# Two-layer transformer with four attention branches and a squared-ReLU feed-forward

A Trainium2 kernel in Tile, and a series of changes to it. Each change is traced through the code, then its result is given.

Each of two layers projects normalised activations, runs four attention branches, mixes their gated lifts, and applies an out projection and a feed-forward with squared ReLU. `WeightStream` loads 268 weight blocks in plan order through three `raw` slots, and the scalar and vector engines split each block into a rounded `whi` and a remainder `wlo`, three slots each; the last block goes to `last_pool`. `mm3` forms a product from three matmuls into PSUM. Attention is emitted by the generator `side_stream`, which `tick` and `ensure` step between the projections' matmuls. Tile derives all waits, and a new tile of a tag whose slots are all held waits until an earlier tile's slot is released.

## The inputs

The reference program's inputs, by name, type and shape:

~~~text
x: float32 [1, 512, 1024]
positions: int32 [1, 512]
norm1_g: float32 [2, 1024]
w_in: float32 [2, 1024, 6616]
mla_q_norm_g: float32 [2, 256]
mla_w_uq: float32 [2, 256, 384]
mla_kv_norm_g: float32 [2, 128]
mla_w_ukv: float32 [2, 128, 512]
nsa_cmp_pe: float32 [2, 2, 32, 64]
nsa_cmp_w: float32 [2, 2, 2048, 64]
fox_f_bias: float32 [2, 4]
w_branch: float32 [2, 4, 256, 1024]
w_out: float32 [2, 1024, 1024]
norm2_g: float32 [2, 1024]
w_up: float32 [2, 1024, 4096]
w_down: float32 [2, 4096, 1024]
final_g: float32 [1024]
~~~

## The kernel

This version passes the check below. Parts that the changes do not touch are left out, as marked.

~~~python
from contextlib import ExitStack
import concourse.bass as bass
import concourse.tile as tile
from concourse import mybir
from concourse._compat import with_exitstack
from concourse.masks import make_identity
F32 = mybir.dt.float32
F32R = mybir.dt.float32r
BF16 = mybir.dt.bfloat16
I32 = mybir.dt.int32
AF = mybir.ActivationFunctionType
ALU = mybir.AluOpType
AX = mybir.AxisListType
P = 128
SEQ = 512
NT = SEQ // P
DM = 1024
KD = DM // P
DFF = 4096
DEPTH = 2
EPS = 1e-6
NEG = -1e30
TAKEN = -3e38
N_KEEP = 128
MLA, NSA, FOX, DSA = 0, 1, 2, 3
LIFT_ORDER = (FOX, MLA, NSA, DSA)
LAG1, LAG2 = 2, 4
ST = 11
SCALE_ACT = True
ON_POOL = ()
AHEAD_RAW = 3
RATES = (0.62, 0.93, 1.17, 1.32, 0.45)
SRC = {
    "c_q": (0, 256), "c_kv": (256, 128), "k_rope": (384, 32),
    "nq": (416, 256), "kc": (672, 64), "vc": (736, 64), "ks": (800, 64),
# ... lines 36 to 41 left out
BLOCKS = {
# ... lines 43 to 48 left out
BA_N = 472
KROPE0, KI0, DW0, FF0, NG0 = 384, 416, 448, 456, 460
def weight_plan():
    plan = []
    def block(layer, key, kt, n):
        for p in range(0, kt, 2):
            plan.append((layer, key, p, min(2, kt - p), n))
    for l in range(DEPTH):
        for b in ("BA", "BF"):
            block(l, (b,), KD, BA_N if b == "BA" else 512)
        block(l, ("uq",), 2, 384)
        block(l, ("ukv",), 1, 512)
        for b in ("BV", "BD", "BN"):
            block(l, (b,), KD, 512)
        for br in LIFT_ORDER:
            for half in range(2):
                block(l, ("gate", br, half), KD, 512)
                block(l, ("lift", br, half), 2, 512)
        for half in range(2):
            block(l, ("out", half), KD, 512)
        block(l, ("up", 0), KD, 512)
        block(l, ("up", 1), KD, 512)
        for c in range(4):
            if c < 3:
                block(l, ("up", 2 * c + 2), KD, 512)
            block(l, ("down", c, 0), KD, 512)
            if c < 3:
                block(l, ("up", 2 * c + 3), KD, 512)
            block(l, ("down", c, 1), KD, 512)
    return plan
class WeightStream:
    def __init__(self, nc, raw, split, wbig, ahead=2, ahead_raw=AHEAD_RAW):
        self.nc, self.raw, self.split, self.wbig = nc, raw, split, wbig
        self.plan = weight_plan()
        self.ahead, self.ahead_raw = ahead, ahead_raw
        self.pos = self.n_dma = self.n_split = 0
        self.raws, self.parts = {}, {}
    def _dma(self, j):
        _, _, _, kk, n = self.plan[j]
        t = self.raw.tile([P, 2, 512], F32, name="raw", tag="raw")
        self.nc.sync.dma_start(t[:, :kk, :n], self.wbig[j, :, :kk, :n])
        self.raws[j] = t
    def _split(self, j):
        _, _, _, kk, n = self.plan[j]
        t = self.raws.pop(j)
        pool, bufs = (self.last_pool, 1) if j == len(self.plan) - 1 else (self.split, 3)
        hi = pool.tile([P, 2, 512], F32R, name="whi", tag="whi", bufs=bufs)
        lo = pool.tile([P, 2, 512], F32R, name="wlo", tag="wlo", bufs=bufs)
        self.nc.scalar.activation(hi[:, :kk, :n], t[:, :kk, :n], AF.Copy)
        eng = self.nc.gpsimd if self.plan[j][1] in ON_POOL and self.plan[j][2] % 4 else self.nc.vector
        eng.tensor_tensor(
            lo[:, :kk, :n], t[:, :kk, :n], hi[:, :kk, :n].bitcast(F32), op=ALU.subtract)
        self.parts[j] = (hi, lo)
    def fetch(self):
        while self.n_dma < 3:
            self._dma(self.n_dma)
            self.n_dma += 1
    def prefetch(self):
        last = len(self.plan)
        while self.n_split < min(self.pos + self.ahead, last):
            while self.n_dma < min(self.n_split + self.ahead_raw, last):
                self._dma(self.n_dma)
                self.n_dma += 1
            self._split(self.n_split)
            self.n_split += 1
    def next(self, layer, key, p):
        assert self.plan[self.pos][:3] == (layer, key, p), (self.plan[self.pos], layer, key, p)
        j = self.pos
        self.pos += 1
        self.prefetch()
        return self.parts.pop(j) + self.plan[j][3:]
@with_exitstack
def kernel_body(
    ctx: ExitStack,
    tc: tile.TileContext,
# ... lines 124 to 134 left out
):
    nc = tc.nc
    act, dve, pool, pe = nc.scalar, nc.vector, nc.gpsimd, nc.tensor
    base = ctx.enter_context(tc.tile_pool(name="base", bufs=1))
    rawp = ctx.enter_context(tc.tile_pool(name="rawp", bufs=3))
    wsp = ctx.enter_context(tc.tile_pool(name="wsp", bufs=3))
    htp = ctx.enter_context(tc.tile_pool(name="htp", bufs=KD))
    small = ctx.enter_context(tc.tile_pool(name="small", bufs=8))
    psa = ctx.enter_context(tc.tile_pool(name="psa", bufs=4, space=bass.MemoryType.PSUM))
    pss = ctx.enter_context(tc.tile_pool(name="pss", bufs=2, space=bass.MemoryType.PSUM))
    pst = ctx.enter_context(tc.tile_pool(name="pst", bufs=1, space=bass.MemoryType.PSUM))
    pso = ctx.enter_context(tc.tile_pool(name="pso", bufs=1, space=bass.MemoryType.PSUM))
    dram = ctx.enter_context(tc.tile_pool(name="dram", bufs=1, space=bass.MemoryType.DRAM))
    def ps_acc():
        return psa.tile([P, 512], F32, name="acc", tag="acc")
    def ps_s():
        return pss.tile([P, 512], F32, name="S", tag="S")
    def ps_t():
        return pst.tile([P, 512], F32, name="T", tag="T")
    def ps_o():
        return pso.tile([P, 512], F32, name="O", tag="O")
    def tiny(shape, tag, bufs=8):
        return small.tile(shape, F32, name=tag, tag=tag, bufs=bufs)
    ident = base.tile([P, P], F32, name="ident")
    make_identity(nc, ident)
    mhalf = base.tile([P, NT], F32, name="mhalf")
    pool.memset(mhalf, -0.5)
    gains = base.tile([P, DEPTH, 19], F32, name="gains")
    nc.scalar.dma_start(gains, gains_in)
    ws = WeightStream(nc, rawp, wsp, wbig)
    def load_x(xp, src):
        xs = []
        for h in range(2):
            t = xp.tile([P, NT, 512], F32, name="x", tag="x")
            nc.sync.dma_start(t, src.rearrange("(m p) d -> p m d", p=P)[:, :, h * 512:(h + 1) * 512])
            xs.append(t)
        return xs
    def split_T(dst_pool, tag, srcs, scale, width=P, ps=ps_t):
        t = ps()
        for m, s in enumerate(srcs):
            pe.transpose(t[:width, m * P:(m + 1) * P], s, ident)
        hi = dst_pool.tile([P, SEQ], F32R, name=tag + "h", tag=tag)
        lo = dst_pool.tile([P, SEQ], F32R, name=tag + "l", tag=tag)
        act.activation(hi[:width], t[:width], AF.Copy, scale=scale)
        dve.scalar_tensor_tensor(lo[:width], t[:width], scale, hi[:width].bitcast(F32), ALU.mult, ALU.subtract)
        return hi, lo
    def split_ps(dst_pool, tag, t):
        hi = dst_pool.tile([P, SEQ], F32R, name=tag + "h", tag=tag)
        lo = dst_pool.tile([P, SEQ], F32R, name=tag + "l", tag=tag)
        act.activation(hi, t, AF.Copy)
        dve.tensor_tensor(lo, t, hi.bitcast(F32), ALU.subtract)
        return hi, lo
    turn = [0]
    def ht_split(srcs, scale):
        t = (ps_s, ps_t, ps_s, ps_o)[turn[0] % 4]()
        turn[0] += 1
        for m, s in enumerate(srcs):
            pe.transpose(t[:, m * P:(m + 1) * P], s, ident)
        hi = htp.tile([P, SEQ], F32R, name="hth", tag="hth")
        lo = htp.tile([P, SEQ], F32R, name="htl", tag="htl")
        last["act"] = act.activation(hi, t, AF.Copy, scale=scale).ins
        last["dve"] = dve.scalar_tensor_tensor(lo, t, scale, hi.bitcast(F32), ALU.mult, ALU.subtract).ins
        return hi, lo
    last = {}
    def norm_half(xs, h, g, ssq, junk):
        ht = [ht_split([xs[h][:, m, kk * P:(kk + 1) * P] for m in range(NT)], g[:, 4 * h + kk:4 * h + kk + 1])
              for kk in range(4)]
        with tc.issue_after(last["act"]):
            sq_half(xs, h, ssq, junk)
        return ht
    def sq_half(xs, h, ssq, junk):
        for m in range(NT):
            j = junk.tile([P, 512], F32, name="sqj", tag="sqj", bufs=2)
            act.activation(j, xs[h][:, m, :], AF.Square, accum_out=ssq[:, h, m:m + 1])
    def rsqrt_mean(ssq, n, tag):
        r = tiny([P, NT], tag, 2)
        dve.tensor_scalar(r, ssq, 1.0 / n, EPS, ALU.mult, ALU.add)
        pool.tensor_tensor(r, r, mhalf, op=ALU.pow)
        return r
    def rms(ssq, tag):
        s = tiny([P, NT], tag + "s", 2)
        dve.tensor_tensor(s, ssq[:, 0, :], ssq[:, 1, :], ALU.add)
        return rsqrt_mean(s, DM, tag)
    def mm3(o, ah, al, bh, bl, start, stop):
        pe.matmul(o, ah, bh, start=start, stop=False)
        pe.matmul(o, ah, bl, start=False, stop=False)
        return pe.matmul(o, al, bh, start=False, stop=stop).ins
    def big(layer, key, xt, evac, kt=KD, token_stationary=True, tick=None, whole=False):
        accs = [ps_acc() for _ in range(4)]
        n = None
        if whole:
            parts = [ws.next(layer, key, p) for p in range(0, kt, 2)]
            for m in range(4):
                c = slice(m * P, (m + 1) * P)
                for k in range(kt):
                    wh, wl, _, n = parts[k // 2]
                    xh, xl = xt[k]
                    mm3(accs[m][:, :n], xh[:, c], xl[:, c], wh[:, k % 2, :n], wl[:, k % 2, :n], k == 0, k == kt - 1)
                evac(m, accs[m][:, :n])
            return
        for p in range(0, kt, 2):
            wh, wl, kk, n = ws.next(layer, key, p)
            for m in range(4):
                for q in range(kk):
                    k = p + q
                    xh, xl = xt[k]
                    c = slice(m * P, (m + 1) * P)
                    if token_stationary:
                        mm3(accs[m][:, :n], xh[:, c], xl[:, c], wh[:, q, :n], wl[:, q, :n], k == 0, k == kt - 1)
                    else:
                        mm3(accs[m], wh[:, q, c], wl[:, q, c], xh, xl, k == 0, k == kt - 1)
                if tick is not None:
                    tick()
        for m in range(4):
            evac(m, accs[m][:, :n] if token_stationary else accs[m])
    def rope(view, tab, rot, heads, tmp, eng):
        shape = [P, NT, heads, rot]
        h = rot // 2
        n = NT * heads * rot
        b = tmp.tile([P, 512], F32, name="rb", tag="dup", bufs=3)[:, :n].rearrange(
            "p (m h r) -> p m h r", m=NT, h=heads)
        c = cosT[:, :, None, tab:tab + rot]
        s = sinT[:, :, None, tab:tab + rot]
        hs = [P, NT, heads, h]
        eng.tensor_tensor(b[:, :, :, :h], view[:, :, :, h:], s[:, :, :, :h].to_broadcast(hs), op=ALU.mult)
        eng.tensor_tensor(b[:, :, :, h:], view[:, :, :, :h], s[:, :, :, h:].to_broadcast(hs), op=ALU.mult)
        eng.tensor_tensor(view, view, c.to_broadcast(shape), op=ALU.mult)
        eng.tensor_tensor(view, view, b, op=ALU.add)
    def heads_of(z, c0, heads, width, off, rot):
        return z[:, :, c0:c0 + heads * width].rearrange("p m (h d) -> p m h d", h=heads)[:, :, :, off:off + rot]
    x_dram = [x_in[0], dram.tile([SEQ, DM], F32, name="xmid")]
    xpool = ExitStack()
    xp = xpool.enter_context(tc.tile_pool(name="x0", bufs=2, reuse_waits="tile"))
    xs = load_x(xp, x_dram[0])
    ws.fetch()
    ssq = tiny([P, 2, NT], "ssq", 2)
    ht = norm_half(xs, 0, gains[:, 0, 0:8], ssq, xp)
    ws.prefetch()
    ht += norm_half(xs, 1, gains[:, 0, 0:8], ssq, xp)
    later = ExitStack()
    later.enter_context(tc.issue_after(last["dve"]))
    identb = base.tile([P, P], BF16, name="identb")
    dve.tensor_copy(identb, ident)
    maskb = base.tile([P, P], BF16, name="maskb")
    pool.memset(maskb, 0.0)
    pool.affine_select(maskb, maskb, pattern=[[-1, P]], compare_op=ALU.is_ge, fill=NEG,
                       base=0, channel_multiplier=1)
    rep = base.tile([32, 4, 32], F32, name="rep")
    dve.tensor_copy(rep, ident[0:32, None, 0:32].to_broadcast([32, 4, 32]))
    cmask = base.tile([P, NT, 32], F32, name="cmask")
    pool.memset(cmask, 1.0)
    pool.affine_select(cmask, cmask, pattern=[[P, NT], [-16, 32]], compare_op=ALU.is_ge, fill=0.0,
                       base=-31, channel_multiplier=1)
    cbias = base.tile([P, NT, 32], F32, name="cbias")
    dve.tensor_scalar(cbias, cmask, 1.0, -NEG, ALU.subtract, ALU.mult)
    cst = base.tile([P, 118], F32, name="cst")
    nc.scalar.dma_start(cst, cst_in)
    inv, sgn, pat = cst[:, 0:56], cst[:, 56:112], cst[:, 112:118]
    fbias = base.tile([P, DEPTH, 4], F32, name="fbias")
    nc.scalar.dma_start(fbias, fbias_in)
    posi = base.tile([P, NT], I32, name="posi")
    nc.scalar.dma_start(posi, pos_in)
    RT = [P, NT, 56]
    posf = base.tile([P, NT], F32, name="posf")
    dve.tensor_copy(posf, posi)
    cosT = base.tile(RT, F32, name="cosT")
    sinT = base.tile(RT, F32, name="sinT")
    TWO_PI = 6.283185307179586
# ... lines 303 to 305 left out
    MAGIC = 1.5 * 2 ** 23
    HALF_PI = 1.5707963267948966
    PI_LIM = 3.1415925
    with tc.tile_pool(name="rope0", bufs=1) as rp:
        ang = rp.tile(RT, F32, name="ang")
        dve.tensor_tensor(ang, posf[:, :, None].to_broadcast(RT), inv[:, None, :].to_broadcast(RT), ALU.mult)
        for dst, quarter in ((sinT, 0.0), (cosT, 0.25)):
            t = rp.tile(RT, F32, name="t", tag="t", bufs=2)
            k = rp.tile(RT, F32, name="k", tag="k", bufs=2)
            dve.tensor_scalar(t, ang, 1.0 / TWO_PI, quarter, ALU.mult, ALU.add)
            dve.tensor_scalar(k, t, MAGIC, None, ALU.add)
            dve.tensor_scalar(k, k, MAGIC, None, ALU.subtract)
            dve.scalar_tensor_tensor(t, k, -C1, ang, ALU.mult, ALU.add)
            dve.scalar_tensor_tensor(t, k, -C2, t, ALU.mult, ALU.add)
            dve.scalar_tensor_tensor(t, k, -C3, t, ALU.mult, ALU.add)
            if quarter:
                dve.tensor_scalar(t, t, HALF_PI, None, ALU.add)
            dve.tensor_scalar(t, t, PI_LIM, -PI_LIM, ALU.min, ALU.max)
            with tc.issue_after(last["act"]):
                act.activation(dst, t, AF.Sin)
        dve.tensor_tensor(sinT, sinT, sgn[:, None, :].to_broadcast(RT), ALU.mult)
    later.close()
    for l in range(DEPTH):
        g2 = gains[:, l, 8:16]
        gq, gkv = gains[:, l, 16:18], gains[:, l, 18:19]
        r = rms(ssq, "r1")
        rhalf = tiny([P, NT], "rh", 2)
        dve.tensor_scalar(rhalf, r, 0.5, None, ALU.mult)
        xpool.close()
        attn = ExitStack()
        ap = attn.enter_context(tc.tile_pool(name=f"attn{l}", bufs=1, reuse_waits="tile"))
        def ztile(tag="z", bufs=3):
            return ap.tile([P, NT, 512], F32, name=tag, tag=tag, bufs=bufs)
        def ptile():
            return ap.tile([P, SEQ], F32, name="P", tag="P", bufs=4)
        def stk(srcs, scale, width=P):
            t = ps_t()
            transposes(t, srcs, width)
            hi = ap.tile([P, SEQ], F32R, name="sth", tag="st", bufs=ST)
            lo = ap.tile([P, SEQ], F32R, name="stl", tag="st", bufs=ST)
            act.activation(hi[:width], t[:width], AF.Copy, scale=scale)
            dve.scalar_tensor_tensor(lo[:width], t[:width], scale, hi[:width].bitcast(F32),
                                     ALU.mult, ALU.subtract)
            return hi, lo
        def transposes(t, srcs, width=P):
            for m, s in enumerate(srcs):
                pe.transpose(t[:width, m * P:(m + 1) * P], s, ident)
        def win(z, c0, w=P):
            return [z[:, m, c0:c0 + w] for m in range(NT)]
        def scores(i, q, k, bias, gate, guard):
            n = P * (i + 1)
            s = ps_s()
# ... lines 358 to 375 left out
            dve.reciprocal(rl, ls)
            if gate is None and SCALE_ACT:
                act.activation(pt[:, :n], pt[:, :n], AF.Copy, scale=rl)
            elif gate is None:
                dve.tensor_scalar(pt[:, :n], pt[:, :n], rl, None, ALU.mult)
            else:
                dve.tensor_scalar(pt[:, :n], pt[:, :n], rl, gate, ALU.mult, ALU.mult)
            return pt
        def turned(i, pt):
            n = P * (i + 1)
            t = ps_t()
            transposes(t, [pt[:, j * P:(j + 1) * P] for j in range(i + 1)])
            pT = ap.tile([P, SEQ], F32, name="PT", tag="PT", bufs=4)
            act.activation(pT[:, :n], t[:, :n], AF.Copy)
            return pT
        def attention(tiles, paths, outs, extra=None, need=None):
            units = [(i, c, 2 * pair + e) for pair in range(2) for i in range(NT)
                     for c in range(len(paths)) for e in range(2)]
            probs, turns, o = {}, {}, None
            for u in range(len(units) + LAG2):
                if u < len(units):
                    i, c, h = units[u]
                    yield from tiles(h)
                    pq, pk, _, pb, pg, guard = paths[c]
                    probs[u] = scores(i, pq(h), pk(h), pb(h), pg(i, h) if pg else None, guard)
                if 0 <= u - LAG1 < len(units):
                    turns[u - LAG1] = turned(units[u - LAG1][0], probs.pop(u - LAG1))
                if u >= LAG2:
                    if need is not None:
                        yield from wait(need)
                        need = None
                    i, c, h = units[u - LAG2]
                    pT = turns.pop(u - LAG2)
                    if i == 0 and c == 0 and h % 2 == 0:
                        o = ps_o()
                    e = h % 2
                    dst = o[64 * e:64 * e + 64, P * i:P * (i + 1)]
                    if extra is not None and c == 0:
                        extra(dst, i, h)
                    for j in range(i + 1):
                        pe.matmul(dst, paths[c][2](j, h), pT[:, j * P:(j + 1) * P],
                                  start=(j == 0 and c == 0 and extra is None),
                                  stop=(j == i and c == len(paths) - 1))
                    if i == NT - 1 and c == len(paths) - 1 and e == 1:
                        outs.append(split_ps_o(o))
                step_top()
                yield
        def split_ps_o(o):
            hi = ap.tile([P, SEQ], F32R, name="oh", tag="oT", bufs=8)
            lo = ap.tile([P, SEQ], F32R, name="ol", tag="oT", bufs=8)
            act.activation(hi, o, AF.Copy)
            dve.tensor_tensor(lo, o, hi.bitcast(F32), ALU.subtract)
            return hi, lo
        def dup(z, c0, w, n):
            t = ap.tile([P, NT, n, w], F32, name="dup", tag="dup", bufs=3)
            pool.tensor_copy(t, z[:, :, None, c0:c0 + w].to_broadcast([P, NT, n, w]))
            return [t[:, m].rearrange("p a d -> p (a d)") for m in range(NT)]
        def stk_heads(srcs, scale, w, parts, c0=0):
            t = ps_t()
            transposes(t, srcs)
            res = []
            for a in range(P // w):
                st = ap.tile([P, SEQ], F32R, name="sts", tag="st", bufs=ST)
                src = t[w * a:w * (a + 1), c0:]
                act.activation(st[0:w, c0:], src, AF.Copy, scale=scale)
                dve.scalar_tensor_tensor(st[w:2 * w, c0:], src, scale, st[0:w, c0:].bitcast(F32),
                                         ALU.mult, ALU.subtract)
                if parts == 3:
                    act.activation(st[2 * w:3 * w, c0:], src, AF.Copy, scale=scale)
                res.append(st)
            return res
        def half_rows(pair_tiles, e):
            return tuple(t[64 * e:64 * e + 64] for t in pair_tiles)
        mixed = [ap.tile([P, NT, 512], F32, name="mix", tag="mix", bufs=2) for _ in range(2)]
        marks = set()
        pace = {"rate": 0.0, "credit": 0.0}
        ranking = []
        def wait(mark):
            while mark not in marks:
                yield
        def step_top():
            if ranking:
                try:
                    next(ranking[0])
                except StopIteration:
                    ranking.pop(0)
        def tick():
            pace["credit"] += pace["rate"]
            while pace["credit"] >= 1:
                pace["credit"] -= 1
                next(side, None)
        def ensure(mark):
            for _ in range(10000):
                if mark in marks:
                    return
                next(side)
            raise RuntimeError(mark)
        def proj(key, z, n=512):
            def evac(m, ps):
                act.activation(z[:, m, :n], ps, AF.Copy, scale=r[:, m:m + 1])
            big(l, (key,), ht, evac, tick=tick)
            marks.add(key)
        def lift(br, oT):
            for half in range(2):
                accs, th = [], []
                def open_gate(m):
                    if m < NT:
                        t = ap.tile([P, 512], F32, name="th", tag="th", bufs=2)
                        act.activation(t, accs[m], AF.Tanh, scale=rhalf[:, m:m + 1])
                        th.append(t)
                big(l, ("gate", br, half), ht, lambda m, ps: accs.append(ps), tick=tick)
                open_gate(0)
                open_gate(1)
                ensure(br)
                wh, wl, kk, n = ws.next(l, ("lift", br, half), 0)
                for m in range(NT):
                    s = ps_s()
                    c = slice(m * P, (m + 1) * P)
                    for k in range(2):
                        mm3(s, oT[k][0][:, c], oT[k][1][:, c], wh[:, k, :], wl[:, k, :], k == 0, k == 1)
                    dst = mixed[half][:, m, :]
                    if br == LIFT_ORDER[0]:
                        dve.scalar_tensor_tensor(dst, th[m], 1.0, s, ALU.add, ALU.mult)
                    else:
                        dve.scalar_tensor_tensor(th[m], th[m], 1.0, s, ALU.add, ALU.mult)
                        pool.tensor_tensor(dst, dst, th[m], op=ALU.add)
                    open_gate(m + 2)
                    tick()
            marks.add(("lifted", br))
        za, zf, zq, zv = ztile(), ztile(), ztile(), ztile("zv", 1)
        kv = ap.tile([P, NT, 640], F32, name="kv", tag="kv")
        kkv = kv[:, :, :384].rearrange("p m (h d) -> p m h d", h=4)
        z_late = {}
        o_fox, o_mla, o_nsa, o_dsa = [], [], [], []
        cT, sel = [], {}
        rc = {}
        def fixed(h):
            return iter(())
        def side_stream():
            yield from wait("BA")
            sc = tiny([P, 2, NT], "mss", 1)
            for m in range(NT):
# ... lines 518 to 547 left out
            ch = ap.tile([P, SEQ], F32R, name="ch", tag="st", bufs=ST)
# ... lines 549 to 552 left out
            for w in range(2):
                t = ptile()
                dve.tensor_scalar(t, cl, pat[:, 3 * w + 1:3 * w + 2], pat[:, 3 * w + 2:3 * w + 3], ALU.mult, ALU.add)
                b = ap.tile([P, SEQ], F32R, name="fb", tag="st", bufs=ST)
# ... lines 557 to 567 left out
            ki_src = dup(za, KI0, 32, 4)
            yield from wait("BF")
            fT = {}
            for c0, sc_ in ((0, 0.125), (256, 1.0)):
# ... lines 572 to 574 left out
            def fox_bias(h):
                def f(s, i, n):
                    rows = slice(32 * h, 32 * h + 32)
                    pe.matmul(s[:, :n], fbs[0][rows, P * i:n], fbs[1][rows, :n], start=False, stop=False)
                    pe.matmul(s[:, P * i:n], identb, maskb, start=False, stop=True)
                return f
# ... lines 581 to 583 left out
            marks.add(FOX)
            yield from wait("BD")
            zd = z_late["BD"]
            rope(heads_of(zd, 256, 8, 32, 0, 8), 48, 8, 8, ap, pool)
# ... lines 588 to 590 left out
            kiT = ap.tile([P, SEQ], F32R, name="kiT", tag="st", bufs=ST)
# ... lines 592 to 598 left out
            def top_keys(i, a):
                n = P * (i + 1)
                for _ in range(N_KEEP // 8):
                    m8 = tiny([P, 8], "m8", 2)
                    dve.max(m8, a[:, :n])
                    dve.match_replace(a[:, :n], m8, a[:, :n], TAKEN)
                    yield
                b = ap.tile([P, n], BF16, name=f"sel{i}", tag=f"sel{i}")
                dve.tensor_scalar(b[:, :n], a[:, :n], -2e38, NEG, ALU.is_ge, ALU.mult)
                sel[i] = b
            for i in range(1, NT):
                n = P * (i + 1)
                a = ap.tile([P, n], F32, name=f"sc{i}", tag=f"sc{i}")
# ... lines 612 to 626 left out
            def mla_tiles(h):
                if h not in mq:
                    mq[h] = tuple(t[:96] for t in stk(win(zq, 96 * h, 96), 96 ** -0.5, 96))
                    yield
                    mk[h] = tuple(t[:96] for t in stk(win(kv, 96 * h, 96), 1.0, 96))
                    yield
# ... lines 633 to 635 left out
            marks.add(MLA)
            yield from wait("BN")
            zn = z_late["BN"]
            rope(heads_of(zn, 0, 8, 64, 0, 16), 32, 16, 8, ap, pool)
            nqT = []
            for p in range(2):
                nqT += stk_heads(win(zn, P * p), 0.125, 64, 2)
                yield
            ksT = stk(dup(zn, 256, 64, 2), 1.0)
            yield
            kwT = stk(dup(zn, 320, 64, 2), 1.0)
            yield
            pet = ap.tile([P, 2, 16], F32, name="pet", tag="pet")
            nc.sync.dma_start(pet, pe_in[l])
            def compress_weights(src):
                ts = [ap.tile([P, 8, 64], F32, name="ck", tag="st", bufs=ST) for _ in range(2)]
                for b, t in enumerate(ts):
                    nc.sync.dma_start(t, src[l, :, 8 * b:8 * b + 8])
                return [ts[i // 8][:, i % 8, :] for i in range(16)]
            ck = compress_weights(cmpk_in)
            def stack(srcs, which):
                dst = ap.tile([P, SEQ], F32, name="stack", tag="st", bufs=ST)
                d3 = dst.rearrange("p (c l) -> p c l", l=16)
                pool.memset(dst[64:128, SEQ - 16:], 0.0)
                t = ps_t()
                transposes(t, srcs)
                t3 = t.rearrange("p (c l) -> p c l", l=16)
                dve.tensor_tensor(d3[0:64], t3[0:64], pet[0:64, which, None, :].to_broadcast([64, 32, 16]), ALU.add)
                dve.tensor_tensor(d3[64:128, 0:31], t3[64:128, 1:32],
                                  pet[64:128, which, None, :].to_broadcast([64, 31, 16]), ALU.add)
                return d3
            kst = stack(dup(zn, 384, 64, 2), 0)
            yield
            s = ps_t()
            for i in range(16):
                for e in range(2):
                    pe.matmul(s[64 * e:64 * e + 64, 0:32], ck[i], kst[:, :, i], start=(i == 0), stop=(i == 15))
            kc2 = ap.tile([P, 64], F32R, name="kc2", tag="kc2")
            act.activation(kc2[:, 0:32], s[:, 0:32], AF.Copy)
            dve.tensor_tensor(kc2[:, 32:64], s[:, 0:32], kc2[:, 0:32].bitcast(F32), ALU.subtract)
            ck = compress_weights(cmpv_in)
            yield
            vst = stack(dup(zv, 384, 64, 2), 1)
            yield
            s = ps_t()
            for i in range(16):
                pe.matmul(s[0:32, 0:64], vst[:, :, i], ck[i], start=(i == 0), stop=(i == 15))
            vcn = ap.tile([32, 64], F32, name="vcn", tag="vcn")
            dve.tensor_copy(vcn, s[0:32, 0:64])
            pc = ptile()
            p4 = pc.rearrange("p (i h c) -> p i h c", i=NT, h=4)
            p3 = pc.rearrange("p (g c) -> p g c", c=32)
            full4 = [P, NT, 4, 32]
            full3 = [P, 16, 32]
            for g in range(2):
                s = ps_s()
                s4 = s.rearrange("p (i h c) -> p i h c", i=2, h=4)
                for i in range(2):
                    for h in range(4):
                        qc = nqT[h][:, P * (2 * g + i):P * (2 * g + i + 1)]
                        pe.matmul(s4[:, i, h, :], qc, kc2, start=True, stop=True)
                    yield
                pg = p4[:, 2 * g:2 * g + 2]
                cb = cbias[:, 2 * g:2 * g + 2, None, :].to_broadcast([P, 2, 4, 32])
                dve.tensor_tensor(pg, s4[:, :, :, 32:64], cb, ALU.add)
                dve.tensor_tensor(pg, pg, s4[:, :, :, 0:32], ALU.add)
            m16 = tiny([P, 16], "m16", 1)
            dve.tensor_reduce(m16, p3, axis=AX.X, op=ALU.max)
            dve.tensor_tensor(p3, p3, m16[:, :, None].to_broadcast(full3), ALU.subtract)
            act.activation(pc, pc, AF.Exp)
            yield
            s = ps_t()
            pe.matmul(s[:, 0:64], rep.rearrange("p a c -> p (a c)"), vcn, start=True, stop=True)
            vcr = ap.tile([P, 64], F32, name="vcr", tag="vcr")
            dve.tensor_copy(vcr, s[:, 0:64])
            dve.tensor_tensor(p4, p4, cmask[:, :, None, :].to_broadcast(full4), ALU.mult)
            l16 = tiny([P, 16], "l16", 1)
            dve.tensor_reduce(l16, p3, axis=AX.X, op=ALU.add)
# ... lines 714 to 716 left out
            dve.tensor_tensor(l4, l4, gs[:, :, 0:4], ALU.mult)
            dve.tensor_tensor(p3, p3, l16[:, :, None].to_broadcast(full3), ALU.mult)
            yield
            t = ps_t()
            transposes(t, [pc[:, P * i:P * (i + 1)] for i in range(NT)])
            pcT = ap.tile([P, SEQ], F32, name="pcT", tag="st", bufs=ST)
            act.activation(pcT, t, AF.Copy)
            dk_src = dup(zn, 448, 64, 2)
            yield
            def cmp_av(dst, i, h):
                rows = slice(32 * h, 32 * h + 32)
                pe.matmul(dst, vcr[rows], pcT[rows, P * i:P * (i + 1)], start=True, stop=False)
            yield from wait(("lifted", FOX))
            yield from attention(fixed, [
                (lambda h: (nqT[h],), lambda h: ksT, lambda j, h: zv[:, j, 320:384], lambda h: None,
                 lambda i, h: gs[:, i, 4 + h:5 + h], True),
                (lambda h: (nqT[h],), lambda h: kwT, lambda j, h: zv[:, j, 448:512], lambda h: None,
                 lambda i, h: gs[:, i, 8 + h:9 + h], True)], o_nsa, extra=cmp_av)
            marks.add(NSA)
            while ranking:
                step_top()
            dqT = []
# ... lines 739 to 743 left out
            def dsa_bias(h):
                def f(s, i, n):
                    pe.matmul(s[:, :n], identb, sel[i][:, :n] if i else maskb, start=False, stop=True)
                return f
            yield from wait(("lifted", MLA))
            yield from attention(fixed, [(
                lambda h: (dqT[h],), lambda h: dkT, lambda j, h: zv[:, j, 256:320], dsa_bias, None, True)], o_dsa)
            marks.add(DSA)
        side = side_stream()
        def second_projections():
            wh, wl, _, _ = ws.next(l, ("uq",), 0)
            for m in range(NT):
                c = slice(m * P, (m + 1) * P)
                s = ps_s()
                for k in range(2):
                    mm3(s[:, :384], cT[k][0][:, c], cT[k][1][:, c], wh[:, k, :384], wl[:, k, :384], k == 0, k == 1)
                act.activation(zq[:, m, :384], s[:, :384], AF.Copy, scale=rc["q"][:, m:m + 1])
            tick()
            wh, wl, _, _ = ws.next(l, ("ukv",), 0)
            for m in range(NT):
                c = slice(m * P, (m + 1) * P)
                s = ps_s()
                mm3(s, cT[2][0][:, c], cT[2][1][:, c], wh[:, 0, :], wl[:, 0, :], True, True)
                act.activation(kkv[:, m, :, 0:64], s[:, 0:256].rearrange("p (h d) -> p h d", h=4), AF.Copy,
                               scale=rc["kv"][:, m:m + 1])
                act.activation(kv[:, m, 384:640], s[:, 256:512], AF.Copy, scale=rc["kv"][:, m:m + 1])
            tick()
            rope(heads_of(zq[:, :, :384], 0, 4, 96, 64, 32), 0, 32, 4, ap, pool)
        proj("BA", za, BA_N)
        pace["rate"] = 0.5
        proj("BF", zf)
        ensure("c")
        second_projections()
        pace["rate"] = RATES[0]
        proj("BV", zv)
        pace["rate"] = RATES[1]
        z_late["BD"] = ztile()
        proj("BD", z_late["BD"])
# ... lines 782 to 794 left out
        xp = xpool.enter_context(tc.tile_pool(name=f"ffn{l}", bufs=2, reuse_waits="tile"))
# ... lines 796 to 798 left out
        for half in range(2):
            def evac(m, ps):
                dve.tensor_tensor(xs[half][:, m, :], ps, xs[half][:, m, :], ALU.add)
            big(l, ("out", half), mt, evac)
            ht += norm_half(xs, half, g2, ssq, xp)
        r2 = rms(ssq, "r2")
        dve.tensor_tensor(r2, r2, r2, ALU.mult)
        def up(b):
            res = []
            def evac(m, ps):
                t = xp.tile([P, SEQ], F32, name="relu", tag="relu", bufs=3)
                act.activation(t, ps, AF.Relu)
                a = xp.tile([P, SEQ], F32, name="sq", tag="sq", bufs=3)
                pool.tensor_tensor(a, t, t, op=ALU.mult)
                hi = xp.tile([P, SEQ], F32R, name="ah", tag="ah", bufs=16)
                lo = xp.tile([P, SEQ], F32R, name="al", tag="al", bufs=16)
                act.activation(hi, t, AF.Square)
                dve.tensor_tensor(lo, a, hi.bitcast(F32), ALU.subtract)
                res.append((hi, lo))
            big(l, ("up", b), ht, evac, token_stationary=False)
            return res
        def down(c, half, at, then=None):
            def evac(m, ps):
                dst = xs[half][:, m, :]
                dve.scalar_tensor_tensor(dst, ps, r2[:, m:m + 1], dst, ALU.mult, ALU.add)
                if then is not None:
                    then(m)
            big(l, ("down", c, half), at, evac, whole=then is not None)
        if l + 1 == DEPTH:
            ws.last_pool = xp
            fg = xp.tile([P, DM], F32, name="fg", tag="fg", bufs=1)
            nc.sync.dma_start(fg, fg_in)
            ov = out[0].rearrange("(m p) d -> m p d", p=P)
        def finish(m):
            j = xp.tile([P, 512], F32, name="sqj", tag="sqj", bufs=2)
# ... lines 834 to 838 left out
            o = xp.tile([P, 512], F32, name="o", tag="relu", bufs=3)
            act.activation(o, xs[0][:, m, :], AF.Copy, scale=rf)
            nc.scalar.dma_start(ov[m][:, 0:512], o)
            o = xp.tile([P, 512], F32, name="o", tag="relu", bufs=3)
# ... lines 843 to 868 left out
def _rope_constants(np):
    inv, sgn = [], []
    for rd in (32, 16, 8):
        v = (500000.0 ** (-np.arange(0, rd, 2, dtype=np.float64) / rd)).astype(np.float32)
        inv += [v, v]
        sgn += [-np.ones(rd // 2, np.float32), np.ones(rd // 2, np.float32)]
    row = np.concatenate(inv + sgn)
    q = np.arange(P) % 32
    pat = np.stack([q == 2, q == 3, q < 2, -1 * (q == 0), -1 * (q == 1), (q == 2) | (q == 3)], 1)
    return np.ascontiguousarray(np.concatenate([np.tile(row, (P, 1)), pat.astype(np.float32)], 1))
# ... lines 879 to 908 left out
def kernel(**inputs):
# ... lines 910 to 919 left out
    arrays = {
# ... lines 921 to 927 left out
        "cmpv": cmp_w[:, 1],
        "pe": pe,
        "fg": np.broadcast_to(inp["final_g"][None], (P, DM)),
    }
    arrays = {f"in_{k}": np.ascontiguousarray(v) for k, v in arrays.items()}
    nc = bacc.Bacc("TRN2", target_bir_lowering=False, num_devices=1)
    args = [nc.dram_tensor(k, a.shape, mybir.dt.from_np(a.dtype), kind="ExternalInput").ap()
            for k, a in arrays.items()]
    args.append(nc.dram_tensor("out_0", (1, SEQ, DM), F32, kind="ExternalOutput").ap())
    with tile.TileContext(nc) as tc:
        kernel_body(tc, *args)
    r = run_bass_kernel_spmd(nc, [arrays], core_ids=[0])
    return r.results[0]["out_0"]
~~~

## The check

Each version is built for the chip and then run in the instruction-level simulator with its race detector on. The run must end, and the outputs must be finite and agree with the reference within bounds. A version can fail by a data race (a PSUM bank conflict among them), a semaphore race, a deadlock, NaN or inf, wrong values, a read of memory that it has not written, or a refusal by the build. The simulator fills memory that was never written with NaN and refuses most reads of bytes that still belong to an earlier tile. Tile gives a tile its slot at its first write; tiles of one tag take their slots in the order in which the code first writes them, while other ready work may be reordered; a deadlock over slots is found when the kernel is built.

## Change 1, to the kernel above

This one passes the check and is taken as given; some later changes start from it.

~~~diff
--- before.py
+++ after.py
@@ -24,12 +24,12 @@
 N_KEEP = 128
 MLA, NSA, FOX, DSA = 0, 1, 2, 3
 LIFT_ORDER = (FOX, MLA, NSA, DSA)
-LAG1, LAG2 = 2, 4
-ST = 11
-SCALE_ACT = True
+LAG1, LAG2 = 2, 3
+ST = 12
+SCALE_ACT = False
 ON_POOL = ()
 AHEAD_RAW = 3
-RATES = (0.62, 0.93, 1.17, 1.32, 0.45)
+RATES = (0.7, 0.7, 1.05, 1.15, 0.6)
 SRC = {
     "c_q": (0, 256), "c_kv": (256, 128), "k_rope": (384, 32),
     "nq": (416, 256), "kc": (672, 64), "vc": (736, 64), "ks": (800, 64),
@@ -199,7 +199,7 @@
     def norm_half(xs, h, g, ssq, junk):
         ht = [ht_split([xs[h][:, m, kk * P:(kk + 1) * P] for m in range(NT)], g[:, 4 * h + kk:4 * h + kk + 1])
               for kk in range(4)]
-        with tc.issue_after(last["act"]):
+        with ExitStack():
             sq_half(xs, h, ssq, junk)
         return ht
     def sq_half(xs, h, ssq, junk):
@@ -272,7 +272,7 @@
     ws.prefetch()
     ht += norm_half(xs, 1, gains[:, 0, 0:8], ssq, xp)
     later = ExitStack()
-    later.enter_context(tc.issue_after(last["dve"]))
+    later.enter_context(ExitStack())
     identb = base.tile([P, P], BF16, name="identb")
     dve.tensor_copy(identb, ident)
     maskb = base.tile([P, P], BF16, name="maskb")
@@ -321,7 +321,7 @@
             if quarter:
                 dve.tensor_scalar(t, t, HALF_PI, None, ALU.add)
             dve.tensor_scalar(t, t, PI_LIM, -PI_LIM, ALU.min, ALU.max)
-            with tc.issue_after(last["act"]):
+            with ExitStack():
                 act.activation(dst, t, AF.Sin)
         dve.tensor_tensor(sinT, sinT, sgn[:, None, :].to_broadcast(RT), ALU.mult)
     later.close()
@@ -428,7 +428,7 @@
             return hi, lo
         def dup(z, c0, w, n):
             t = ap.tile([P, NT, n, w], F32, name="dup", tag="dup", bufs=3)
-            pool.tensor_copy(t, z[:, :, None, c0:c0 + w].to_broadcast([P, NT, n, w]))
+            dve.tensor_copy(t, z[:, :, None, c0:c0 + w].to_broadcast([P, NT, n, w]))
             return [t[:, m].rearrange("p a d -> p (a d)") for m in range(NT)]
         def stk_heads(srcs, scale, w, parts, c0=0):
             t = ps_t()
@@ -670,9 +670,10 @@
             for i in range(16):
                 for e in range(2):
                     pe.matmul(s[64 * e:64 * e + 64, 0:32], ck[i], kst[:, :, i], start=(i == 0), stop=(i == 15))
-            kc2 = ap.tile([P, 64], F32R, name="kc2", tag="kc2")
-            act.activation(kc2[:, 0:32], s[:, 0:32], AF.Copy)
-            dve.tensor_tensor(kc2[:, 32:64], s[:, 0:32], kc2[:, 0:32].bitcast(F32), ALU.subtract)
+            kch = ap.tile([P, 32], F32R, name="kch", tag="kch")
+            kcl = ap.tile([P, 32], F32R, name="kcl", tag="kcl")
+            act.activation(kch, s[:, 0:32], AF.Copy)
+            dve.tensor_tensor(kcl, s[:, 0:32], kch.bitcast(F32), ALU.subtract)
             ck = compress_weights(cmpv_in)
             yield
             vst = stack(dup(zv, 384, 64, 2), 1)
@@ -687,18 +688,15 @@
             p3 = pc.rearrange("p (g c) -> p g c", c=32)
             full4 = [P, NT, 4, 32]
             full3 = [P, 16, 32]
-            for g in range(2):
-                s = ps_s()
-                s4 = s.rearrange("p (i h c) -> p i h c", i=2, h=4)
-                for i in range(2):
-                    for h in range(4):
-                        qc = nqT[h][:, P * (2 * g + i):P * (2 * g + i + 1)]
-                        pe.matmul(s4[:, i, h, :], qc, kc2, start=True, stop=True)
-                    yield
-                pg = p4[:, 2 * g:2 * g + 2]
-                cb = cbias[:, 2 * g:2 * g + 2, None, :].to_broadcast([P, 2, 4, 32])
-                dve.tensor_tensor(pg, s4[:, :, :, 32:64], cb, ALU.add)
-                dve.tensor_tensor(pg, pg, s4[:, :, :, 0:32], ALU.add)
+            s = ps_s()
+            s3 = s.rearrange("p (g c) -> p g c", c=32)
+            for i in range(NT):
+                for h in range(4):
+                    qc = nqT[h][:, P * i:P * (i + 1)]
+                    pe.matmul(s3[:, 4 * i + h, :], qc, kch, start=True, stop=False)
+                    pe.matmul(s3[:, 4 * i + h, :], qc, kcl, start=False, stop=True)
+            dve.tensor_tensor(p4, s.rearrange("p (i h c) -> p i h c", i=NT, h=4),
+                              cbias[:, :, None, :].to_broadcast(full4), ALU.add)
             m16 = tiny([P, 16], "m16", 1)
             dve.tensor_reduce(m16, p3, axis=AX.X, op=ALU.max)
             dve.tensor_tensor(p3, p3, m16[:, :, None].to_broadcast(full3), ALU.subtract)
@@ -935,6 +933,7 @@
             for k, a in arrays.items()]
     args.append(nc.dram_tensor("out_0", (1, SEQ, DM), F32, kind="ExternalOutput").ap())
     with tile.TileContext(nc) as tc:
-        kernel_body(tc, *args)
+        with tc.manual_schedule():
+            kernel_body(tc, *args)
     r = run_bass_kernel_spmd(nc, [arrays], core_ids=[0])
     return r.results[0]["out_0"]
~~~

## Change 2, to the kernel above

~~~diff
--- before.py
+++ after.py
@@ -28,6 +28,10 @@
 ST = 11
 SCALE_ACT = True
 ON_POOL = ()
+W_AHEAD = 4
+P_BUFS = 4
+PT_BUFS = 4
+NSA_WAIT = True
 AHEAD_RAW = 3
 RATES = (0.62, 0.93, 1.17, 1.32, 0.45)
 SRC = {
@@ -77,7 +81,7 @@
             block(l, ("down", c, 1), KD, 512)
     return plan
 class WeightStream:
-    def __init__(self, nc, raw, split, wbig, ahead=2, ahead_raw=AHEAD_RAW):
+    def __init__(self, nc, raw, split, wbig, ahead=W_AHEAD, ahead_raw=AHEAD_RAW):
         self.nc, self.raw, self.split, self.wbig = nc, raw, split, wbig
         self.plan = weight_plan()
         self.ahead, self.ahead_raw = ahead, ahead_raw
@@ -99,8 +103,8 @@
         eng.tensor_tensor(
             lo[:, :kk, :n], t[:, :kk, :n], hi[:, :kk, :n].bitcast(F32), op=ALU.subtract)
         self.parts[j] = (hi, lo)
-    def fetch(self):
-        while self.n_dma < 3:
+    def fetch(self, n):
+        while self.n_dma < n:
             self._dma(self.n_dma)
             self.n_dma += 1
     def prefetch(self):
@@ -162,12 +166,15 @@
     gains = base.tile([P, DEPTH, 19], F32, name="gains")
     nc.scalar.dma_start(gains, gains_in)
     ws = WeightStream(nc, rawp, wsp, wbig)
-    def load_x(xp, src):
+    def load_x(xp, src, between=lambda h: None):
         xs = []
         for h in range(2):
             t = xp.tile([P, NT, 512], F32, name="x", tag="x")
-            nc.sync.dma_start(t, src.rearrange("(m p) d -> p m d", p=P)[:, :, h * 512:(h + 1) * 512])
+            for q in range(2):
+                c = slice(256 * q, 256 * q + 256)
+                nc.sync.dma_start(t[:, :, c], src.rearrange("(m p) d -> p m d", p=P)[:, :, 512 * h:][:, :, c])
             xs.append(t)
+            between(h)
         return xs
     def split_T(dst_pool, tag, srcs, scale, width=P, ps=ps_t):
         t = ps()
@@ -265,8 +272,7 @@
     x_dram = [x_in[0], dram.tile([SEQ, DM], F32, name="xmid")]
     xpool = ExitStack()
     xp = xpool.enter_context(tc.tile_pool(name="x0", bufs=2, reuse_waits="tile"))
-    xs = load_x(xp, x_dram[0])
-    ws.fetch()
+    xs = load_x(xp, x_dram[0], lambda h: ws.fetch(h + 1))
     ssq = tiny([P, 2, NT], "ssq", 2)
     ht = norm_half(xs, 0, gains[:, 0, 0:8], ssq, xp)
     ws.prefetch()
@@ -337,7 +343,7 @@
         def ztile(tag="z", bufs=3):
             return ap.tile([P, NT, 512], F32, name=tag, tag=tag, bufs=bufs)
         def ptile():
-            return ap.tile([P, SEQ], F32, name="P", tag="P", bufs=4)
+            return ap.tile([P, SEQ], F32, name="P", tag="P", bufs=P_BUFS)
         def stk(srcs, scale, width=P):
             t = ps_t()
             transposes(t, srcs, width)
@@ -385,7 +391,7 @@
             n = P * (i + 1)
             t = ps_t()
             transposes(t, [pt[:, j * P:(j + 1) * P] for j in range(i + 1)])
-            pT = ap.tile([P, SEQ], F32, name="PT", tag="PT", bufs=4)
+            pT = ap.tile([P, SEQ], F32, name="PT", tag="PT", bufs=PT_BUFS)
             act.activation(pT[:, :n], t[:, :n], AF.Copy)
             return pT
         def attention(tiles, paths, outs, extra=None, need=None):
@@ -726,7 +732,8 @@
             def cmp_av(dst, i, h):
                 rows = slice(32 * h, 32 * h + 32)
                 pe.matmul(dst, vcr[rows], pcT[rows, P * i:P * (i + 1)], start=True, stop=False)
-            yield from wait(("lifted", FOX))
+            if NSA_WAIT:
+                yield from wait(("lifted", FOX))
             yield from attention(fixed, [
                 (lambda h: (nqT[h],), lambda h: ksT, lambda j, h: zv[:, j, 320:384], lambda h: None,
                  lambda i, h: gs[:, i, 4 + h:5 + h], True),
@@ -809,10 +816,10 @@
                 t = xp.tile([P, SEQ], F32, name="relu", tag="relu", bufs=3)
                 act.activation(t, ps, AF.Relu)
                 a = xp.tile([P, SEQ], F32, name="sq", tag="sq", bufs=3)
-                pool.tensor_tensor(a, t, t, op=ALU.mult)
+                act.activation(a, t, AF.Square)
                 hi = xp.tile([P, SEQ], F32R, name="ah", tag="ah", bufs=16)
                 lo = xp.tile([P, SEQ], F32R, name="al", tag="al", bufs=16)
-                act.activation(hi, t, AF.Square)
+                act.activation(hi, a, AF.Copy)
                 dve.tensor_tensor(lo, a, hi.bitcast(F32), ALU.subtract)
                 res.append((hi, lo))
             big(l, ("up", b), ht, evac, token_stationary=False)
~~~

The change raises the weight split lookahead to four, loads each `x` half in two DMAs interleaved with `ws.fetch`, and squares the `up` activations on the scalar engine, among named constants. Two things are to be checked: whether the three `whi` and `wlo` slots can serve splits issued four blocks ahead, and whether the `load_x` DMAs cover both `x` tiles exactly before they are read.

`next` sets `pos` to j+1 and `prefetch` then emits splits through block j+4, while `whi` and `wlo` have 3 slots each. Split j+3 takes block j's slot, released once block j's matmuls have read it. Those matmuls need split j, which already holds its slot. Raw tile k takes the slot of raw k-3, released by split k-3. Every slot wait of these tags therefore points to a lower block. First writes of one tag keep code order while other ready work may pass them, so a waiting split does not hold back the matmuls that free its slot. The `whole` path on the last four blocks needs 264 to 266 in `wsp` and 267 in `last_pool`, which is 3 + 1 slots.

For each h and q, `load_x` reads source columns 512h + 256q onward and writes `t[:, :, c]`, 256 columns each. Four DMAs cover both tiles once, and the transposes and `Square` reads wait for them. `ws.fetch` leaves `n_dma` at 2; `prefetch` raises it to 3 before `_split(0)`.

In `up`, `hi` is a rounded copy of `a` and `lo` is `a` minus `hi`, so the pair still carries the square.

Verdict: it passes the check.

Result: the version passed the check.

## Change 3, on top of change 1

~~~diff
--- before.py
+++ after.py
@@ -28,7 +28,6 @@
 ST = 12
 SCALE_ACT = False
 ON_POOL = ()
-AHEAD_RAW = 3
 RATES = (0.7, 0.7, 1.05, 1.15, 0.6)
 SRC = {
     "c_q": (0, 256), "c_kv": (256, 128), "k_rope": (384, 32),
@@ -77,7 +76,7 @@
             block(l, ("down", c, 1), KD, 512)
     return plan
 class WeightStream:
-    def __init__(self, nc, raw, split, wbig, ahead=2, ahead_raw=AHEAD_RAW):
+    def __init__(self, nc, raw, split, wbig, ahead=2, ahead_raw=5):
         self.nc, self.raw, self.split, self.wbig = nc, raw, split, wbig
         self.plan = weight_plan()
         self.ahead, self.ahead_raw = ahead, ahead_raw
@@ -477,17 +476,14 @@
             marks.add(key)
         def lift(br, oT):
             for half in range(2):
-                accs, th = [], []
-                def open_gate(m):
-                    if m < NT:
-                        t = ap.tile([P, 512], F32, name="th", tag="th", bufs=2)
-                        act.activation(t, accs[m], AF.Tanh, scale=rhalf[:, m:m + 1])
-                        th.append(t)
-                big(l, ("gate", br, half), ht, lambda m, ps: accs.append(ps), tick=tick)
-                open_gate(0)
-                open_gate(1)
+                th = []
+                def evac(m, ps):
+                    t = ap.tile([P, 512], F32, name="th", tag="th", bufs=2)
+                    act.activation(t, ps, AF.Tanh, scale=rhalf[:, m:m + 1])
+                    th.append(t)
+                big(l, ("gate", br, half), ht, evac, tick=tick)
+                wh, wl, kk, n = ws.next(l, ("lift", br, half), 0)
                 ensure(br)
-                wh, wl, kk, n = ws.next(l, ("lift", br, half), 0)
                 for m in range(NT):
                     s = ps_s()
                     c = slice(m * P, (m + 1) * P)
@@ -499,7 +495,6 @@
                     else:
                         dve.scalar_tensor_tensor(th[m], th[m], 1.0, s, ALU.add, ALU.mult)
                         pool.tensor_tensor(dst, dst, th[m], op=ALU.add)
-                    open_gate(m + 2)
                     tick()
             marks.add(("lifted", br))
         za, zf, zq, zv = ztile(), ztile(), ztile(), ztile("zv", 1)
@@ -647,12 +642,8 @@
             yield
             pet = ap.tile([P, 2, 16], F32, name="pet", tag="pet")
             nc.sync.dma_start(pet, pe_in[l])
-            def compress_weights(src):
-                ts = [ap.tile([P, 8, 64], F32, name="ck", tag="st", bufs=ST) for _ in range(2)]
-                for b, t in enumerate(ts):
-                    nc.sync.dma_start(t, src[l, :, 8 * b:8 * b + 8])
-                return [ts[i // 8][:, i % 8, :] for i in range(16)]
-            ck = compress_weights(cmpk_in)
+            ck = rawp.tile([P, 16, 64], F32, name="raw", tag="raw")
+            nc.sync.dma_start(ck, cmpk_in[l])
             def stack(srcs, which):
                 dst = ap.tile([P, SEQ], F32, name="stack", tag="st", bufs=ST)
                 d3 = dst.rearrange("p (c l) -> p c l", l=16)
@@ -669,18 +660,19 @@
             s = ps_t()
             for i in range(16):
                 for e in range(2):
-                    pe.matmul(s[64 * e:64 * e + 64, 0:32], ck[i], kst[:, :, i], start=(i == 0), stop=(i == 15))
+                    pe.matmul(s[64 * e:64 * e + 64, 0:32], ck[:, i, :], kst[:, :, i], start=(i == 0), stop=(i == 15))
             kch = ap.tile([P, 32], F32R, name="kch", tag="kch")
             kcl = ap.tile([P, 32], F32R, name="kcl", tag="kcl")
             act.activation(kch, s[:, 0:32], AF.Copy)
             dve.tensor_tensor(kcl, s[:, 0:32], kch.bitcast(F32), ALU.subtract)
-            ck = compress_weights(cmpv_in)
+            ck = rawp.tile([P, 16, 64], F32, name="raw", tag="raw")
+            nc.sync.dma_start(ck, cmpv_in[l])
             yield
             vst = stack(dup(zv, 384, 64, 2), 1)
             yield
             s = ps_t()
             for i in range(16):
-                pe.matmul(s[0:32, 0:64], vst[:, :, i], ck[i], start=(i == 0), stop=(i == 15))
+                pe.matmul(s[0:32, 0:64], vst[:, :, i], ck[:, i, :], start=(i == 0), stop=(i == 15))
             vcn = ap.tile([32, 64], F32, name="vcn", tag="vcn")
             dve.tensor_copy(vcn, s[0:32, 0:64])
             pc = ptile()
@@ -749,23 +741,20 @@
             marks.add(DSA)
         side = side_stream()
         def second_projections():
-            wh, wl, _, _ = ws.next(l, ("uq",), 0)
+            uqh, uql, _, _ = ws.next(l, ("uq",), 0)
+            ukh, ukl, _, _ = ws.next(l, ("ukv",), 0)
             for m in range(NT):
                 c = slice(m * P, (m + 1) * P)
                 s = ps_s()
                 for k in range(2):
-                    mm3(s[:, :384], cT[k][0][:, c], cT[k][1][:, c], wh[:, k, :384], wl[:, k, :384], k == 0, k == 1)
+                    mm3(s[:, :384], cT[k][0][:, c], cT[k][1][:, c], uqh[:, k, :384], uql[:, k, :384], k == 0, k == 1)
                 act.activation(zq[:, m, :384], s[:, :384], AF.Copy, scale=rc["q"][:, m:m + 1])
-            tick()
-            wh, wl, _, _ = ws.next(l, ("ukv",), 0)
-            for m in range(NT):
-                c = slice(m * P, (m + 1) * P)
                 s = ps_s()
-                mm3(s, cT[2][0][:, c], cT[2][1][:, c], wh[:, 0, :], wl[:, 0, :], True, True)
+                mm3(s, cT[2][0][:, c], cT[2][1][:, c], ukh[:, 0, :], ukl[:, 0, :], True, True)
                 act.activation(kkv[:, m, :, 0:64], s[:, 0:256].rearrange("p (h d) -> p h d", h=4), AF.Copy,
                                scale=rc["kv"][:, m:m + 1])
                 act.activation(kv[:, m, 384:640], s[:, 256:512], AF.Copy, scale=rc["kv"][:, m:m + 1])
-            tick()
+                tick()
             rope(heads_of(zq[:, :, :384], 0, 4, 96, 64, 32), 0, 32, 4, ap, pool)
         proj("BA", za, BA_N)
         pace["rate"] = 0.5
~~~

The change sets `ahead_raw` to five, loads `ck` through the `raw` tag, writes all four `th` tiles before the lift matmuls, and takes both second-projection weights up front. Two things are to be checked: whether the three `raw` slots free in issue order for the prefetches and `ck`, and whether in `second_projections` every `whi` and `wlo` split gets a slot without waiting on matmuls emitted later.

Before split j, `prefetch` issues raw tiles through j+4 into three slots. Raw k waits for split k-3, which needs an earlier DMA and a `whi` and a `wlo` slot, so the raw loads stall while splits stand still. `ck` comes after `yield from wait("BN")`, later than `second_projections`.

In the plan `uq` is block 8 and `ukv` block 9. The first `ws.next` emits split 10, so `whi` holds blocks 8, 9 and 10. The second emits split 11, whose `hi` needs block 8's slot, read by the `uqh` matmuls of all four m, emitted afterwards. Under `tc.manual_schedule()` each engine keeps emitted order, so split 11 stands ahead of the first evacuation into `zq` on the scalar engine. The m = 0 products fill both `S` slots; m = 1 needs that evacuation. Split 11 waits for m = 1, m = 1 for the evacuation, the evacuation for split 11. Raws 11, 12 and 13 keep their slots, so raw 14 waits too.

`lift` has a second fault, four `th` writes on two slots ahead of their readers, but the code reaches it later.

Verdict: it deadlocks.

Result: the version deadlocked.

~~~text
DeadlockException: Deadlock detected!
Tile whi_644 (needed by I-646, InstActivation from kernel.py::96) is waiting for a slot of tag 'whi' (without tag= or offset=, a tile's tag is its name) of pool 'wsp' (bufs=3); all of that tag's slots are held by whi_539, whi_604, whi_638.
Tile S_662 (needed by I-663, InstMatmult from kernel.py::218) is waiting for a slot of tag 'S' (without tag= or offset=, a tile's tag is its name) of pool 'pss' (bufs=2); all of that tag's slots are held by S_648, S_656.
Tile raw_636 (needed by I-637, InstDMACopy from kernel.py::88) is waiting for a slot of tag 'raw' (without tag= or offset=, a tile's tag is its name) of pool 'rawp' (bufs=3); all of that tag's slots are held by raw_485, raw_537, raw_602.
[cut]
~~~

## Change 4, on top of change 2

~~~diff
--- before.py
+++ after.py
@@ -28,10 +28,6 @@
 ST = 11
 SCALE_ACT = True
 ON_POOL = ()
-W_AHEAD = 4
-P_BUFS = 4
-PT_BUFS = 4
-NSA_WAIT = True
 AHEAD_RAW = 3
 RATES = (0.62, 0.93, 1.17, 1.32, 0.45)
 SRC = {
@@ -81,7 +77,7 @@
             block(l, ("down", c, 1), KD, 512)
     return plan
 class WeightStream:
-    def __init__(self, nc, raw, split, wbig, ahead=W_AHEAD, ahead_raw=AHEAD_RAW):
+    def __init__(self, nc, raw, split, wbig, ahead=2, ahead_raw=AHEAD_RAW):
         self.nc, self.raw, self.split, self.wbig = nc, raw, split, wbig
         self.plan = weight_plan()
         self.ahead, self.ahead_raw = ahead, ahead_raw
@@ -343,7 +339,7 @@
         def ztile(tag="z", bufs=3):
             return ap.tile([P, NT, 512], F32, name=tag, tag=tag, bufs=bufs)
         def ptile():
-            return ap.tile([P, SEQ], F32, name="P", tag="P", bufs=P_BUFS)
+            return ap.tile([P, SEQ], F32, name="P", tag="P", bufs=4)
         def stk(srcs, scale, width=P):
             t = ps_t()
             transposes(t, srcs, width)
@@ -391,7 +387,7 @@
             n = P * (i + 1)
             t = ps_t()
             transposes(t, [pt[:, j * P:(j + 1) * P] for j in range(i + 1)])
-            pT = ap.tile([P, SEQ], F32, name="PT", tag="PT", bufs=PT_BUFS)
+            pT = ap.tile([P, SEQ], F32, name="PT", tag="PT", bufs=4)
             act.activation(pT[:, :n], t[:, :n], AF.Copy)
             return pT
         def attention(tiles, paths, outs, extra=None, need=None):
@@ -732,8 +728,7 @@
             def cmp_av(dst, i, h):
                 rows = slice(32 * h, 32 * h + 32)
                 pe.matmul(dst, vcr[rows], pcT[rows, P * i:P * (i + 1)], start=True, stop=False)
-            if NSA_WAIT:
-                yield from wait(("lifted", FOX))
+            yield from wait(("lifted", FOX))
             yield from attention(fixed, [
                 (lambda h: (nqT[h],), lambda h: ksT, lambda j, h: zv[:, j, 320:384], lambda h: None,
                  lambda i, h: gs[:, i, 4 + h:5 + h], True),
~~~

The change returns the weight split lookahead to two and inlines the buffer constants and the NSA wait, keeping the divided `x` loads and the scalar-engine squaring. Two things are to be checked: whether every `raw` tile is loaded before `_split` pops it when `ws.fetch` issues only two, and whether the three `whi` and `wlo` slots plus `last_pool` hold the four parts of the `whole` path.

`load_x` calls `ws.fetch(1)` and then `ws.fetch(2)`, so `n_dma` is 2 when `prefetch` first runs. Its inner loop runs while `n_dma < min(self.n_split + self.ahead_raw, last)`, hence it issues raw 2 before `_split(0)` and raw 3 before `_split(1)`. Before any split j the count is at least j+3, or 268 at the end of the plan, so `self.raws.pop(j)` always finds a tile whose DMA was emitted. Raws j, j+1 and j+2 fill the three slots, and raw j+2 takes the one that split j-1, emitted earlier, releases.

The plan ends with `("down", 3, 1)`, blocks 264 to 267. The `whole` path calls `ws.next` four times before its first matmul. The first call sets `pos` to 265 and emits splits through 266; split 266 takes the slot of block 263, whose matmuls in `("down", 3, 0)` are already emitted. The second call emits split 267 from `self.last_pool` with `bufs` 1. The `wsp` pool then holds 264, 265 and 266, and `last_pool` holds 267, so all four parts stay live until the loop has read them.

Verdict: it passes the check.

Result: the version passed the check.

## Change 5, on top of change 1

~~~diff
--- before.py
+++ after.py
@@ -477,17 +477,14 @@
             marks.add(key)
         def lift(br, oT):
             for half in range(2):
-                accs, th = [], []
-                def open_gate(m):
-                    if m < NT:
-                        t = ap.tile([P, 512], F32, name="th", tag="th", bufs=2)
-                        act.activation(t, accs[m], AF.Tanh, scale=rhalf[:, m:m + 1])
-                        th.append(t)
-                big(l, ("gate", br, half), ht, lambda m, ps: accs.append(ps), tick=tick)
-                open_gate(0)
-                open_gate(1)
+                th = []
+                def evac(m, ps):
+                    t = ap.tile([P, 512], F32, name="th", tag="th", bufs=2)
+                    act.activation(t, ps, AF.Tanh, scale=rhalf[:, m:m + 1])
+                    th.append(t)
+                big(l, ("gate", br, half), ht, evac, tick=tick)
+                wh, wl, kk, n = ws.next(l, ("lift", br, half), 0)
                 ensure(br)
-                wh, wl, kk, n = ws.next(l, ("lift", br, half), 0)
                 for m in range(NT):
                     s = ps_s()
                     c = slice(m * P, (m + 1) * P)
@@ -499,7 +496,6 @@
                     else:
                         dve.scalar_tensor_tensor(th[m], th[m], 1.0, s, ALU.add, ALU.mult)
                         pool.tensor_tensor(dst, dst, th[m], op=ALU.add)
-                    open_gate(m + 2)
                     tick()
             marks.add(("lifted", br))
         za, zf, zq, zv = ztile(), ztile(), ztile(), ztile("zv", 1)
~~~

The change evacuates all four gate accumulators into `th` tiles inside `big`, and calls `ws.next` for the lift weights before `ensure(br)`. Two things are to be checked: whether the third and fourth `th` writes can get one of two slots when `th[0]` is read only in the later loop, and whether the splits issued by `ws.next` can finish ahead of that read.

`th` has two slots, and `evac` emits four `Tanh` writes at the end of `big`. The third takes the slot of `th[0]`, whose reader in the first branch is `dve.scalar_tensor_tensor(dst, th[m], 1.0, s, ALU.add, ALU.mult)`, emitted in the later loop. The version it starts from runs under `tc.manual_schedule()`, so each engine keeps emitted order. The Trainium skill, under "PSUM — Partial Sum Buffer", calls the scalar and vector queues strict FIFO.

`("lift", FOX, 0)` is block 26, so its `ws.next` emits split 28. The `hi` activation of that split stands behind the third `th` write on the scalar queue. Its `lo` subtraction needs that `hi`, and on the vector queue it stands ahead of the m = 0 reader of `th[0]`.

The third `th` write waits for that reader, the reader for the `lo` subtraction, the subtraction for `hi`, and `hi` for the third `th` write. The circle is closed. The m = 0 product keeps one of the two `S` slots, since its vector reader is stuck, and raws 28, 29 and 30 keep all three `raw` slots.

Verdict: it deadlocks.

Result: the version deadlocked.

~~~text
DeadlockException: Deadlock detected!
Tile raw_2059 (needed by I-2060, InstDMACopy from kernel.py::89) is waiting for a slot of tag 'raw' (without tag= or offset=, a tile's tag is its name) of pool 'rawp' (bufs=3); all of that tag's slots are held by raw_1732, raw_1818, raw_1923.
Tile S_1959 (needed by I-1960, InstMatmult from kernel.py::219) is waiting for a slot of tag 'S' (without tag= or offset=, a tile's tag is its name) of pool 'pss' (bufs=2); all of that tag's slots are held by S_1929, S_1937.
Tile th_1919 (needed by I-1920, InstActivation from kernel.py::483) is waiting for a slot of tag 'th' (without tag= or offset=, a tile's tag is its name) of pool 'attn0' (bufs=2); all of that tag's slots are held by th_1915, th_1917.
[cut]
~~~
